# Two-branch layer: mLSTM and index-masked attention, gated projections, residual layer norm

A Trainium2 kernel in Tile, and a series of changes to it. Each change is traced through the code, then its result is given.

The main loop walks the weight tiles `t` from 5 to 112. Each tile is loaded into a `wst` buffer by the SP queue, split into a high part on ACT and a low part on DVE, and multiplied on PE, into a `proj` bank where `product` takes one from `out_bank`; the previous tile's bank is evacuated before each product. In the middle of each product `side` runs the jobs of that slot and then advances every generator in `procs` by one step, in the order in which they were started: attention heads, mLSTM heads and the sample part. Buffers share slots by tag, and a slot passes on when the last reader of its tile is done. `tc.manual_schedule()` keeps the order in which the code issues work, and Tile adds the semaphores between engines.

## The inputs

The reference program's inputs, by name, type and shape:

~~~text
x_prompt: float32 [1, 256, 1024]
x_sample: float32 [1, 32, 1024]
cache_k: float32 [1, 256, 8, 128]
cache_v: float32 [1, 256, 8, 128]
cache_idx_k: float32 [1, 256, 64]
state_C: float32 [1, 4, 256, 256]
state_n: float32 [1, 4, 256]
state_m: float32 [1, 4]
w_in: float32 [1024, 11856]
b_gates: float32 [8]
a_norm_g: float32 [1024]
w_out_a: float32 [1024, 1024]
w_out_b: float32 [1024, 1024]
w_o: float32 [1024, 1024]
rel_bias: float32 [32, 8]
ln_g: float32 [1024]
ln_b: float32 [1024]
~~~

## The kernel

This version passes the check below. Parts that the changes do not touch are left out, as marked.

~~~python
from collections import defaultdict
from contextlib import ExitStack
import numpy as np
import concourse.bass as bass
import concourse.tile as tile
from concourse import mybir
from concourse._compat import with_exitstack
F32 = mybir.dt.float32
F32R = mybir.dt.float32r
BF = mybir.dt.bfloat16
AF = mybir.ActivationFunctionType
OP = mybir.AluOpType
AX = mybir.AxisListType
PSUM = bass.MemoryType.PSUM
DRAM = bass.MemoryType.DRAM
D = 1024
TP = 256
TS = 32
T = TP + TS
KT = D // 128
AH, AD = 4, 256
BH, BD = 8, 128
IH, ID = 8, 64
CHUNK = 64
WARM = 18
MID = 4
FIRST = 5
LEAD = T + 128 * FIRST
CALM = 8
PAST = 256
ALPHA = 2.0 ** 0.25
LN_EPS = 1e-5
HEAD_EPS = 1e-6
NREL = 416
REL0 = 287
RUNS = (8, 12, 16, 23, 32, 46, 64, 91)
MASK = -1e30
NOT_ADMISSIBLE = -3.0e38
TAKEN = -3.39e38
TAKEN_LIMIT = -3.2e38
SIZES = [("qa", 1024), ("ka", 1024), ("va", 1024), ("oa", 1024), ("za", 1024), ("ia", 4), ("fa", 4),
         ("qb", 1024), ("kb", 1024), ("vb", 1024), ("zb", 1024), ("qi", 512), ("ki", 64), ("wi", 8),
         ("ga", 1024), ("gb", 1024)]
START = {}
_o = 0
# ... lines 46 to 48 left out
def tile_order():
    order = [("sm", 0)] + [("qi", j) for j in range(4)]
    for h in range(BH):
        order += [("qb", h), ("kb", h)]
    order += [("vb", k) for k in range(KT)]
    for h in range(AH):
        for n in ("qa", "ka"):
            order += [(n, 2 * h), (n, 2 * h + 1)]
    order += [("va", k) for k in range(KT)]
    order += [("zb", j) for j in range(8)]
    for h in range(AH):
        for j in (2 * h, 2 * h + 1):
            order += [("oa", j), ("za", j)]
    for j in range(8):
        order += [("gb", j), ("wb", j)]
    for j in range(8):
        order += [("ga", j), ("wa", j)]
    order += [("wo", k) for k in range(KT)]
    return order
ORDER = tile_order()
NT = len(ORDER)
POS = {t: i for i, t in enumerate(ORDER)}
def ap_of(t, offset, dims):
    return bass.AP(tensor=t.tensor, offset=t.offset + offset, ap=dims)
@with_exitstack
def body(ctx, tc, a, o):
    nc = tc.nc
    pe, act, dve, pool, sp = nc.tensor, nc.scalar, nc.vector, nc.gpsimd, nc.sync
    P = ctx.enter_context(tc.tile_pool(name="keep", bufs=1))
    ps = ctx.enter_context(tc.tile_pool(name="ps", bufs=1, space=PSUM))
    dr = ctx.enter_context(tc.tile_pool(name="dr", bufs=1, space=DRAM))
    ctx.enter_context(tc.manual_schedule())
    def sb(name, shape, dt=F32, tag=None, bufs=1):
        return P.tile(shape, dt, name=name, tag=tag or name, bufs=bufs)
    def bank(name, n=512):
        return ps.tile([128, 512], F32, name=name, tag="side", bufs=6)
    jobs = defaultdict(list)
    procs = []
    def at(slot, fn, *args):
        jobs[slot].append((fn, args))
    def start(slot, gen):
        at(slot, procs.append, gen)
    store, lazy = {}, {}
    stage = {}
    split = {}
    high = set()
    loaded = set()
    def load_tile(t):
        if t >= NT or t in loaded:
            return
        loaded.add(t)
        stage[t] = sb(f"wst{t}", [128, KT * 128], tag="wst", bufs=8)
        sp.dma_start(stage[t], a["w"][:, t - FIRST])
    def pair(name):
        return (sb(f"wh{name}", [128, KT * 128], F32R, tag="wh", bufs=4),
                sb(f"wl{name}", [128, KT * 128], F32R, tag="wl", bufs=4))
    def split_hi(t):
        if t >= NT or t in high:
            return
        load_tile(t)
        split[t] = pair(t)
        act.copy(split[t][0], stage[t])
        high.add(t)
    def split_lo(t):
        if t >= NT:
            return
        wh, wl = split[t]
        dve.tensor_tensor(wl, stage[t], wh.bitcast(F32), OP.subtract)
    xh = sb("xh", [128, KT, T], F32R)
    xl = sb("xl", [128, KT, T], F32R)
    warm = sb("warm", [128, 256], BF)
    dve.memset(warm, 0.0)
    wp = bank("warm_p")
    def keep_warm(n):
        for _ in range(n):
            pe.matmul(wp[:, :256], lhsT=warm[:, :128], rhs=warm, start=True, stop=True)
    keep_warm(WARM)
    early = sb("early", [128, 2064], tag="v1l")
    bms = early[:, 512:1088].rearrange("p (g t) -> p g t", g=2)
    kiT = early[:, 1088:1376]
    cki = early[:, 1376:1632]
# ... lines 130 to 164 left out
    def bias_table():
        r = rtab
        row = dr.tile([8, 384], F32, name="rrow")
        rows = dr.tile([8, 320], F32, name="rrows")
        scr = dr.tile([128, 8, 384], F32, name="rscr")
        scs = dr.tile([TS, 8, 320], F32, name="rscs")
# ... lines 171 to 211 left out
    def evac_small(p):
        sm = early[:, 1632:1920]
        store["sm"] = sm
        act.copy(sm, p[:, :T])
        at(cur[0] + 1, small_parts)
# ... lines 217 to 231 left out
    def index_weights():
        rows = dr.tile([8, T], F32, name="rwi")
# ... lines 234 to 246 left out
    def gates():
# ... lines 248 to 297 left out
        rows = dr.tile([6, 4, T], F32, name="rgate")
# ... lines 299 to 329 left out
    def evac_qi(j, p):
        act.copy(qis[:, j], p[:, TP:T])
        half = (slice(0, 64), slice(64, 128))
        parts = [(e, slice(t0, t1), slice(c, c + t1 - t0))
                 for e, t0, t1, c in ((0, 64, 128, 128), (0, 128, 256, 0), (1, 64, 256, 192))]
        for e, new, c in parts:
            act.copy(qst[half[e], j, c], p[half[e], new])
        for e, new, c in parts:
            own, other = half[e], half[1 - e]
            dve.tensor_tensor(qst[other, j, c], p[own, new], qst[own, j, c].bitcast(F32), OP.subtract)
    def index():
# ... lines 341 to 400 left out
        dve.memset(acc[0:64, 256 + 64:384], NOT_ADMISSIBLE)
        mk = sb("mk", [128, 384], tag="lg", bufs=3)
        mks = srel[0]
        dve.tensor_scalar(mk, acc, TAKEN_LIMIT, MASK, op0=OP.is_gt, op1=OP.mult)
        dve.tensor_scalar(mks, accs, TAKEN_LIMIT, MASK, op0=OP.is_gt, op1=OP.mult)
        yield
        for h in range(0, 8, 2):
            dve.tensor_tensor(bm[:, h:h + 2], bm[:, h:h + 2], mk[:, None, :].to_broadcast([128, 2, 384]), OP.add)
            if h % 4 == 0:
                yield
        dve.tensor_tensor(bms, bms, mks[:, None, :].to_broadcast([128, 2, T]), OP.add)
        store["masked"] = True
    qbT = sb("qbT", [128, 8, T], tag="a1")
    kbT = sb("kbT", [128, 8, T], tag="a2")
    vn = sb("vn", [128, 2, D], tag="a6")
    vs = sb("vs", [128, 2, 128], tag="v1s")
    xs0 = sb("xs0", [128, KT, TS])
    at(10, lambda: sp.dma_start(xs0, a["first"][:, :, TP:T]))
    cv = sb("cv", [128, 2, D], tag="cv")
    obT = qbT
    def load_cache_k():
        lazy["ckT"] = sb("ckT", [128, 8, PAST], tag="a4")
        sp.dma_start(lazy["ckT"], a["cache_k"])
    at(18, load_cache_k)
    at(22, lambda: sp.dma_start(cv, a["cache_v"]))
    scale = float(np.float32(BD ** -0.5))
    def two_parts(name, src, hi_tag, lo_tag, bufs=1):
        hi, lo = (sb(f"{name}{n}", list(src.shape), F32R, tag=t, bufs=bufs) for n, t in (("h", hi_tag), ("l", lo_tag)))
        act.copy(hi, src)
        dve.tensor_tensor(lo, src, hi.bitcast(F32), OP.subtract)
        return hi, lo
    def three(out, lh, ll, rh, rl, first=True, last=True):
        pe.matmul(out, lhsT=lh, rhs=rh, start=first, stop=False)
        pe.matmul(out, lhsT=lh, rhs=rl, start=False, stop=False)
        pe.matmul(out, lhsT=ll, rhs=rh, start=False, stop=last)
    def sample_logits():
        two = range(2)
        lazy["as"] = q = [bank(f"as{g}") for g in two]
        for c, keys in ((slice(0, 256), lazy["ckT"]), (slice(256, T), kbT[:, :, TP:T])):
            for g in two:
                for i in range(4):
                    h = 4 * g + i
                    pe.matmul(q[g][32 * i:32 * i + 32, c], lhsT=qbT[:, h, TP:T], rhs=keys[:, h], start=True, stop=True)
    def attn_sample():
        while "masked" not in store:
            yield
        two = range(2)
        q = lazy["as"]
        lgs = []
        for g in two:
            lg = sb(f"lgs{g}", [128, 384], tag="lg", bufs=3)[:, :T]
            lgs.append(lg)
            st = sb(f"sts{g}", [128, 4], tag="st", bufs=3)
            dve.scalar_tensor_tensor(lg, q[g][:, :T], scale, bms[:, g], op0=OP.mult, op1=OP.add)
            dve.tensor_reduce(st[:, 0:1], lg, axis=AX.X, op=OP.max, negate=True)
            act.activation(lg, lg, AF.Exp, bias=st[:, 0:1], accum_out=st[:, 2:3])
            dve.reciprocal(st[:, 1:2], st[:, 2:3])
            dve.tensor_scalar(lg, lg, st[:, 1:2], None, op0=OP.mult)
        pts = [sb(f"pst{g}", [128, 384], tag="kw", bufs=2) for g in two]
        for g in two:
            dve.memset(pts[g][:, 256:384], 0.0)
        yield
        yield
        p = [bank(f"aspt{g}") for g in two]
        for g in two:
            for b in two:
                pe.transpose(p[g][:, 128 * b:128 * b + 128], lgs[g][:, 128 * b:128 * b + 128], ident)
        for g in two:
            pe.transpose(p[g][:TS, 256:384], lgs[g][:, 256:T], ident)
        for g in two:
            act.copy(pts[g][:, 0:256], p[g][:, 0:256])
            for i in range(4):
                r = slice(32 * i, 32 * i + 32)
                act.copy(pts[g][r, 256 + 32 * i:288 + 32 * i], p[g][:TS, 256 + 32 * i:288 + 32 * i])
        yield
        q = [bank(f"os{g}") for g in two]
        for g in two:
            for b in range(3):
                for i in range(4):
                    c = slice(128 * (4 * g + i), 128 * (4 * g + i) + 128)
                    pe.matmul(q[g][32 * i:32 * i + 32, 0:128],
                              lhsT=pts[g][:, 128 * b + 32 * i:128 * b + 32 * i + 32],
                              rhs=cv[:, b, c] if b < 2 else vs[:, g], start=(b == 0), stop=(b == 2))
        on = [sb(f"on{g}", [128, 128], tag="ba", bufs=2) for g in two]
        for g in two:
            act.copy(on[g], q[g][:, 0:128])
        yield
        p = bank("ost")
        for g in two:
            pe.transpose(p[:, 128 * g:128 * g + 128], on[g], ident)
        act.copy(obT[:, :, TP:T], p[:, 0:256].rearrange("p (h t) -> p h t", h=8))
    def attn(h):
        while "masked" not in store:
            yield
        bm = store["bm"]
        qh, ql = two_parts(f"q{h}", qbT[:, h, 128:256], "qph", "qpl")
        kh, kl = two_parts(f"k{h}", kbT[:, h, 0:256], "kph", "kpl")
        yield
        q = bank(f"al{h}")
        pe.matmul(q[:, 256:384], lhsT=qbT[:, h, 0:128], rhs=kbT[:, h, 0:128], start=True, stop=True)
        three(q[:, 0:256], qh, ql, kh, kl)
        lg = sb(f"lg{h}", [128, 384], tag="lg", bufs=3)
        st = sb(f"st{h}", [128, 8], tag="st", bufs=3)
        dve.scalar_tensor_tensor(lg, q[:, :384], scale, bm[:, h], op0=OP.mult, op1=OP.add)
        parts = (slice(0, 256), slice(256, 384))
        for i, s in enumerate(parts):
            dve.tensor_reduce(st[:, i:i + 1], lg[:, s], axis=AX.X, op=OP.max, negate=True)
        yield
        for i, s in enumerate(parts):
            act.activation(lg[:, s], lg[:, s], AF.Exp, bias=st[:, i:i + 1], accum_out=st[:, 4 + i:5 + i])
        yield
        dve.reciprocal(st[:, 2:4], st[:, 4:6])
        for i, s in enumerate(parts):
            dve.tensor_scalar(lg[:, s], lg[:, s], st[:, 2 + i:3 + i], None, op0=OP.mult)
        yield
        vh, vl = two_parts(f"v{h}", vn[:, 0, 128 * h:128 * h + 128], "vph", "vpl")
        p = bank(f"apt{h}")
        for i, c in enumerate((256, 0, 128)):
            pe.transpose(p[:, 128 * i:128 * i + 128], lg[:, c:c + 128], ident)
        pt = sb(f"pt{h}", [128, 128], tag="sw", bufs=2)
        ph, pl = (sb(f"pt{n}{h}", [128, 256], F32R, tag="hn", bufs=2) for n in "hl")
        act.copy(ph, p[:, 0:256])
        act.copy(pt, p[:, 256:384])
        dve.tensor_tensor(pl, p[:, 0:256], ph.bitcast(F32), OP.subtract)
        yield
        c = slice(128 * h, 128 * h + 128)
        q = bank(f"av{h}")
        three(q[:, 0:256], vh, vl, ph, pl, last=False)
        pe.matmul(q[:, 128:256], lhsT=vn[:, 1, c], rhs=pt, start=False, stop=True)
        act.copy(obT[:, h, 0:TP], q[:, 0:TP])
    qaT = sb("qaT", [128, 8, T], tag="a3")
    kaT = sb("kaT", [128, 8, T])
    def load_states():
        lazy["stC"] = sb("stC", [128, 4, 2, 257])
        sp.dma_start(lazy["stC"], a["state_C"])
    def load_state():
        lazy["v1h"] = sb("v1h", [128, AH, 2, 258], F32R, tag="cv")
        lazy["v1l"] = sb("v1l", [128, AH, 2, 258], F32R, tag="v1l")
        pool.memset(lazy["v1h"][:, :, :, 256:258].bitcast(F32), 1.0)
        pool.memset(lazy["v1l"][:, :, :, 256:258].bitcast(F32), 0.0)
    at(POS["zb", 7], load_state)
    at(POS["qa", 6], load_states)
    def mlstm(h):
        d = slice(2 * h, 2 * h + 2)
        qh, ql = two_parts(f"qa{h}", qaT[:, d, 0:256], "kw", "kw", 2)
        kh, kl = two_parts(f"ka{h}", kaT[:, d, 0:128], "kph", "kpl")
        yield
        yield
        GT = lazy["GT"]
        s = bank(f"s{h}")
        for kd in range(2):
            three(s[:, 0:256], kh[:, kd], kl[:, kd], qh[:, kd], ql[:, kd], kd == 0, kd == 1)
        for kd in range(2):
            pe.matmul(s[:, 256:384], lhsT=kaT[:, 2 * h + kd, 128:256], rhs=qaT[:, 2 * h + kd, 128:256],
                      start=(kd == 0), stop=(kd == 1))
        sw = sb(f"sw{h}", [128, 384], tag="sw", bufs=2)
        dve.tensor_tensor(sw, s[:, 0:384], wmat[:, h], OP.mult)
        yield
        swh = sb(f"swh{h}", [128, 384], F32R, tag="lg", bufs=3)
        swl = sb(f"swl{h}", [128, 384], F32R, tag="lg", bufs=3)
        act.copy(swh, sw)
        dve.tensor_tensor(swl, sw, swh.bitcast(F32), OP.subtract)
        v1h, v1l = lazy["v1h"][:, h], lazy["v1l"][:, h]
        v = lazy["va"][:, :, 256 * h:256 * h + 256]
        act.copy(v1h[:, :, 0:256], v)
        dve.tensor_tensor(v1l[:, :, 0:256], v, v1h[:, :, 0:256].bitcast(F32), OP.subtract)
        yield
        yield
        num = [bank(f"n{h}{b}") for b in range(2)]
        for lb, c, sb_ in ((0, 0, 0), (1, 128, 0), (1, 256, 1)):
            first, last = sb_ == 0, sb_ == lb
            c = slice(c, c + 128)
            pe.matmul(num[lb][:, :258], lhsT=swh[:, c], rhs=v1h[:, sb_], start=first, stop=False)
            pe.matmul(num[lb][:, :258], lhsT=swh[:, c], rhs=v1l[:, sb_], start=False, stop=False)
            pe.matmul(num[lb][:, :258], lhsT=swl[:, c], rhs=v1h[:, sb_], start=False, stop=last)
        hn = yield from head_norm(h, num, gnat[:, :, 1, h], tag="hn", bufs=2)
        yield
        while "state_done" not in store or cur[0] <= POS["za", 2 * h + 1] + 1:
            yield
        bah, bal = branch_a()
        ba = []
        for vb in range(2):
            p = bank(f"ht{h}{vb}")
            c = slice(128 * vb, 128 * vb + 128)
            for b in range(2):
                pe.transpose(p[:, 128 * b:128 * b + 128], hn[:, b, c], ident)
            ba.append(sb(f"ba{h}{vb}", [128, TP], tag="ba", bufs=2))
            dve.tensor_tensor(ba[vb], p[:, :TP], GT[:, 2 * h + vb, :TP], OP.mult)
        yield
        for vb in range(2):
            j = 2 * h + vb
            act.copy(bah[:, j, :TP], ba[vb])
            dve.tensor_tensor(bal[:, j, :TP], ba[vb], bah[:, j, :TP].bitcast(F32), OP.subtract)
    def k_weighted(h):
        if h == 0:
            lazy["kwh"] = sb("kwh", [128, AH, 2, 256], F32R, tag="a1")
            lazy["kwl"] = sb("kwl", [128, AH, 2, 256], F32R, tag="a3")
        kwh, kwl = lazy["kwh"][:, h], lazy["kwl"][:, h]
        p = bank(f"kt{h}")
        for kd in range(2):
            for b in range(2):
                pe.transpose(p[:, 256 * b + 128 * kd:256 * b + 128 * kd + 128],
                             kaT[:, 2 * h + kd, 128 * b:128 * b + 128], ident)
        for b in range(2):
            k = slice(256 * b, 256 * b + 256)
            act.activation(kwh[:, b], p[:, k], AF.Identity, scale=gnat[:, b, 2, h:h + 1])
            dve.scalar_tensor_tensor(kwl[:, b], p[:, k], gnat[:, b, 2, h:h + 1], kwh[:, b].bitcast(F32),
                                     op0=OP.mult, op1=OP.subtract)
    def state_prompt(h):
        kwh, kwl, v1h, v1l = (lazy[n][:, h] for n in ("kwh", "kwl", "v1h", "v1l"))
        if h == 0:
            lazy["oc"] = sb("oc_all", [128, AH, 2, 257], tag="a6")
        oc = lazy["oc"][:, h]
        for kd in range(2):
            p = ps.tile([128, 512], F32, name=f"c{h}{kd}", tag="proj", bufs=2)
            k = slice(128 * kd, 128 * kd + 128)
            for b in range(2):
                pe.matmul(p[:, :258], lhsT=kwh[:, b, k], rhs=v1h[:, b], start=(b == 0), stop=False)
                pe.matmul(p[:, :258], lhsT=kwh[:, b, k], rhs=v1l[:, b], start=False, stop=False)
                pe.matmul(p[:, :258], lhsT=kwl[:, b, k], rhs=v1h[:, b], start=False, stop=(b == 1))
            act.copy(oc[:, kd], p[:, :257])
            if h == AH - 1:
                act.dma_start(o["C_prompt"][:, h, kd:kd + 1], oc[:, kd:kd + 1])
        if h < AH - 1:
            act.dma_start(o["C_prompt"][:, h], oc)
    def branch_a():
        if "bah" not in lazy:
            lazy["bah"] = sb("bah", [128, 8, T], F32R, tag="a1")
            lazy["bal"] = sb("bal", [128, 8, T], F32R, tag="a6")
        return lazy["bah"], lazy["bal"]
    def head_norm(h, num, emn, **kw):
        n = len(num)
        bs = sb(f"bs{h}", [128, n, 6], tag="bs", bufs=2)
        ag = sb(f"ag{h}", [128, n, 2], tag="ag", bufs=2)
        dd = sb(f"dd{h}", [128, n, 2], tag="dd", bufs=2)
        hn = sb(f"hn{h}", [128, n, 256], **kw)
        for b in range(n):
            dve.bn_stats(bs[:, b], num[b][:, 0:256])
            dve.tensor_copy(dd[:, b, 0:1], num[b][:, 256:257])
            dve.bn_aggr(ag[:, b], bs[:, b])
        d0, d1 = dd[:, :, 0], dd[:, :, 1]
        dve.scalar_tensor_tensor(d1, d0, -1.0, d0, op0=OP.mult, op1=OP.max)
        dve.tensor_tensor(d1, d1, emn, OP.max)
        dve.tensor_mul(d0, d1, d1)
        dve.scalar_tensor_tensor(d0, d0, HEAD_EPS, ag[:, :, 1], op0=OP.mult, op1=OP.add)
        pool.tensor_tensor(d1, d0, mhalf[:, :n], OP.pow)
        yield
        dve.scalar_tensor_tensor(d0, ag[:, :, 0], -1.0, d1, op0=OP.mult, op1=OP.mult)
        for b in range(n):
            act.activation(hn[:, b], num[b][:, 0:256], AF.Identity, bias=dd[:, b, 0:1], scale=dd[:, b, 1:2])
        return hn
    def sample_scores():
        lazy["ss"] = s = bank("ss")
        for h in range(AH):
            for kd in range(2):
                pe.matmul(s[32 * h:32 * h + 32, 0:TS], lhsT=kaT[:, 2 * h + kd, TP:T], rhs=qaT[:, 2 * h + kd, TP:T],
                          start=(kd == 0), stop=(kd == 1))
    def mlstm_sample():
# ... lines 659 to 666 left out
        for h in range(AH):
            r = slice(32 * h, 32 * h + 32)
            dve.tensor_tensor(sw[r, r], s[r, 0:TS], wms[r], OP.mult)
        qs = sb("qs", [128, 8, TS])
        for h in range(AH):
            dve.tensor_tensor(qs[:, 2 * h:2 * h + 2], q3[:, 2 * h:2 * h + 2],
                              qscale[:, h:h + 1, :].to_broadcast([128, 2, TS]), OP.mult)
        yield
        p = bank("vks")
        v1 = sb("v1s", [128, 258], tag="v1s")
        dve.memset(v1[:, 256:258], 1.0)
        for kd in range(2):
            pe.transpose(p[:, 128 * kd:128 * kd + 128], tail[:, kd].rearrange("p h t -> p (h t)"), ident)
        act.copy(v1[:, 0:256], lazy["vas"])
        kw = sb("kws", [128, 258], tag="sw", bufs=2)
        dve.tensor_scalar(kw[:, 0:256], p[:, 0:256], gns[:, 2:3], None, op0=OP.mult)
        yield
        stk = sb("stk", [96, 2, AH, 258], F32R, tag="a6")
        cst_k, cst_v = stk[:, 0, :, 0:256], stk[:, 1]
        hi = [sb(f"hi{i}", [128, 258], F32R, tag="hn", bufs=2) for i in range(2)]
        for i, (src, n) in enumerate(((kw, 256), (v1, 258))):
            act.copy(hi[i][:, :n], src[:, :n])
            for h in range(AH):
                r = slice(32 * h, 32 * h + 32)
                dst = stk[:, i, h, :n]
                lo, hh = ((64, (0, 32)), (32, (0, 64)))[i]
                dve.tensor_tensor(dst[lo:lo + 32], src[r, :n], hi[i][r, :n].bitcast(F32), OP.subtract)
                for c in hh:
                    act.copy(dst[c:c + 32], src[r, :n])
                if h % 2:
                    yield
        num = bank("ns")
        pe.matmul(num[:, :257], lhsT=sw, rhs=v1[:, :257], start=True, stop=False)
        for kd in range(2):
            for h in range(AH):
                pe.matmul(num[32 * h:32 * h + 32, :257], lhsT=qs[:, 2 * h + kd], rhs=stC[:, h, kd],
                          start=False, stop=(kd == 1))
        hn = yield from head_norm("s", [num], gns[:, 1:2])
        yield
        for h in range(AH):
            k, v = cst_k[:, h], cst_v[:, h]
            for kd in range(2):
                p = bank(f"cs{h}{kd}")
                pe.matmul(p[:, :258], lhsT=k[:, 128 * kd:128 * kd + 128], rhs=v, start=True, stop=True)
                dve.scalar_tensor_tensor(stC[:, h, kd], stC[:, h, kd], decb[:, h:h + 1], p[:, :257],
                                         op0=OP.mult, op1=OP.add)
            yield
        store["state_done"] = True
        at(cur[0] + 2, lambda: sp.dma_start(o["C_sample"], stC))
        while cur[0] <= POS["za", 7] + 1:
            yield
        GT = lazy["GT"]
        bah, bal = branch_a()
        p = bank("hts")
        for vb in range(2):
            pe.transpose(p[:, 128 * vb:128 * vb + 128], hn[:, 0, 128 * vb:128 * vb + 128], ident)
        ba = sb("bas", [128, 2, 4, TS], tag="ba", bufs=2)
        for vb in range(2):
            dve.tensor_tensor(ba[:, vb], p[:, 128 * vb:128 * vb + 128].rearrange("p (h t) -> p h t", h=4),
                              GT[:, vb:8:2, TP:T], OP.mult)
        yield
        for vb in range(2):
            act.copy(bah[:, vb:8:2, TP:T], ba[:, vb])
            dve.tensor_tensor(bal[:, vb:8:2, TP:T], ba[:, vb], bah[:, vb:8:2, TP:T].bitcast(F32), OP.subtract)
    mhalf = sb("mhalf", [128, 3])
    at(20, lambda: dve.memset(mhalf, -0.5))
    tmp_sig = {}
    def halves(hi, lo, j, v):
        act.copy(lazy[hi][:, j], v)
        dve.tensor_tensor(lazy[lo][:, j], v, lazy[hi][:, j].bitcast(F32), OP.subtract)
    def natural_copies(dst, p):
        for i in (2, 0, 1, 3):
            act.copy(dst[:, i // 2, 512 * (i % 2):512 * (i % 2) + 512], p[i])
    def evac(t, p):
        n, j = ORDER[t]
        if p is None:
            return
        q = None if n in ("vb", "va") else p[:, :T]
        if n == "sm":
            evac_small(p)
# ... lines 747 to 750 left out
        elif n == "kb":
            act.copy(kbT[:, j], q)
            if j == BH - 1:
                at(t + 3, lambda: sp.dma_start(o["k"], kbT))
        elif n == "vb":
            if j == KT - 1:
                natural_copies(vn, p)
                act.copy(vs, p[4][:, 0:256].rearrange("p (g c) -> p g c", g=2))
                at(t + 5, lambda: sp.dma_start(o["v"][0:TP].rearrange("(b p) c -> p b c", p=128), vn[:, 0:2]))
                for g in range(2):
                    at(t + 5, lambda g=g: sp.dma_start(
                        ap_of(o["v"], TP * D + 512 * g, [[128, 4], [D, TS], [1, 128]]), vs[:, g]))
        elif n == "qa":
            act.copy(qaT[:, j], q)
# ... lines 765 to 808 left out
    def moving(n):
        if n == "wb":
            return lazy["bbh"], lazy["bbl"]
        if n == "wa":
            return lazy["bah"], lazy["bal"]
        return xh, xl
    def product(t, side):
        n, j = ORDER[t]
        if n == "wo":
            natural(t, 0)
            side()
            natural(t, 1)
            return None
        if n in ("vb", "va"):
            return values(t, n, j, side)
        h, l = moving(n)
        wh, wl = split.pop(t)
        p = out_bank(t)
        for k in range(KT):
            if k == MID:
                side()
            c = slice(128 * k, 128 * k + 128)
            pe.matmul(p[:, :T], lhsT=wh[:, c], rhs=h[:, k], start=(k == 0), stop=False)
            pe.matmul(p[:, :T], lhsT=wh[:, c], rhs=l[:, k], start=False, stop=False)
            pe.matmul(p[:, :T], lhsT=wl[:, c], rhs=h[:, k], start=False, stop=(k == KT - 1))
        return p
    def values(t, n, k, side):
# ... lines 836 to 861 left out
        return banks
    def natural(t, rows, columns=(0, 1)):
        k = t - POS["wo", 0]
        if k == 0:
# ... lines 866 to 882 left out
    def out_bank(t):
        if t < FIRST:
            return bank(f"pj{t}")
        return ps.tile([128, 512], F32, name=f"pj{t}", tag="proj", bufs=2)
    def first_products():
        p = [out_bank(t) for t in range(FIRST)]
        for k, (wh, wl) in enumerate(leads):
            for tiles in ((0,), (1, 2, 3, 4)) if k == 0 else (range(FIRST),):
                for w, x in ((wh, xh), (wh, xl), (wl, xh)):
                    for t in tiles:
                        new = slice(CHUNK if ORDER[t][0] == "qi" else 0, T)
                        pe.matmul(p[t][:, new], lhsT=w[:, 128 * t:128 * t + 128], rhs=x[:, k, new],
                                  start=(k == 0 and w is wh and x is xh), stop=(k == KT - 1 and w is wl))
        return p
    def load_tail():
        lazy["xn"] = sb("xn", [128, 2, D], tag="vaT")
        sq = sb("sq", [128, 4, 256], tag="stC")
        lazy["zs"], lazy["gs"], lazy["bs"], lazy["xs"] = (sq[:, i] for i in range(4))
        lazy["bst"] = sb("bst", [128, 2, 2, 6], tag="sg", bufs=3)
        lazy["bss"] = sb("bss", [128, 4, 6])
        sp.dma_start(lazy["xn"], a["x_nat"][0:TP].rearrange("(b p) c -> p b c", p=128))
        sp.dma_start(lazy["xs"], ap_of(a["x_nat"], TP * D, [[256, 4], [D, TS], [1, 256]]))
    def load_affine():
        lazy["z"] = sb("z_", [128, 2, D], tag="xl")
        gb = sb("lngb", [128, 2, D], tag="xh")
        lazy["g"], lazy["b"] = gb[:, 0], gb[:, 1]
        for n, src in (("g", "ln_g"), ("b", "ln_b")):
            sp.dma_start(lazy[n], ap_of(a[src], 0, [[0, 128], [1, D]]))
            for q in range(4):
                sp.dma_start(lazy[n + "s"][32 * q:32 * q + 32], ap_of(a[src], 256 * q, [[0, 32], [1, 256]]))
    at(POS["ga", 3], load_tail)
    at(POS["wo", 0], load_affine)
    def statistics(b, r, records):
        mv = sb(f"mv{b}", [128, 2])
        nr = sb(f"nr{b}", [128, 2])
        dve.bn_aggr(mv[r], records)
        dve.tensor_scalar(mv[r, 1:2], mv[r, 1:2], LN_EPS, None, op0=OP.add)
        pool.tensor_tensor(nr[r, 1:2], mv[r, 1:2], mhalf[r, 0:1], OP.pow)
        return mv, nr
    def finish():
        z, zs, bst, bss = lazy["z"], lazy["zs"], lazy["bst"], lazy["bss"]
        g, be = lazy["g"], lazy["b"]
        def residual(b, c):
            half = slice(512 * c, 512 * c + 512)
            dve.scalar_tensor_tensor(z[:, b, half], lazy["xn"][:, b, half], ALPHA, lazy["yp", b][c],
                                     op0=OP.mult, op1=OP.add)
            dve.bn_stats(bst[:, b, c], z[:, b, half])
        def centred(b):
            mv, nr = statistics(b, slice(0, 128), bst[:, b].rearrange("p a b -> p (a b)"))
            dve.scalar_tensor_tensor(z[:, b], z[:, b], mv[:, 0:1], g, op0=OP.subtract, op1=OP.mult)
            return nr[:, 1:2]
        def scaled(b, rs):
            for c in (slice(0, 512), slice(512, 1024)):
                dve.scalar_tensor_tensor(z[:, b, c], z[:, b, c], rs, be[:, c], op0=OP.mult, op1=OP.add)
        def put(b, c):
            c = slice(512 * c, 512 * c + 512)
            sp.dma_start(o["y"][128 * b:128 * b + 128, c], z[:, b, c])
        late = range(NT - 4, NT)
        for rows in (0, 2, 1):
            for c in range(2 if rows < 2 else 1):
                for t in late if rows < 2 else range(POS["wo", 0], NT):
                    natural(t, rows, (c,))
        for c in range(2):
            residual(0, c)
        rs = centred(0)
        p, = lazy["yp", 2]
        r = slice(96, 128)
        dve.scalar_tensor_tensor(zs, lazy["xs"], ALPHA, p[:, 0:256], op0=OP.mult, op1=OP.add)
        dve.bn_stats(bss[:, 3], zs)
        for q in range(3):
            dve.tensor_copy(bss[r, q], bss[32 * q:32 * q + 32, 3])
        mv, nr = statistics(2, r, bss[r].rearrange("p a b -> p (a b)"))
        for q in range(4):
            pool.tensor_copy(nr[32 * q:32 * q + 32, 0:1], mv[r, 0:1])
        for q in range(3):
            pool.tensor_copy(nr[32 * q:32 * q + 32, 1:2], nr[r, 1:2])
        scaled(0, rs)
        for c in range(2):
            put(0, c)
        residual(1, 0)
        dve.scalar_tensor_tensor(zs, zs, nr[:, 0:1], lazy["gs"], op0=OP.subtract, op1=OP.mult)
        dve.scalar_tensor_tensor(zs, zs, nr[:, 1:2], lazy["bs"], op0=OP.mult, op1=OP.add)
        sp.dma_start(ap_of(o["y"], TP * D, [[256, 4], [D, TS], [1, 256]]), zs)
        residual(1, 1)
        rs = centred(1)
        state_prompt(1)
        scaled(1, rs)
        for c in range(2):
            put(1, c)
        for h in range(2, AH):
            state_prompt(h)
    start(FIRST + 3, index())
    s0 = POS["vb", 7] + 4
    start(s0 - 2, attn_sample())
    for h in range(BH):
        start(s0 + 2 + (5 * h) // 2, attn(h))
    for h in range(AH):
        start(POS["za", 2 * h + 1] - 4, mlstm(h))
    start(POS["zb", 2], mlstm_sample())
    for h in range(AH):
        at(POS["wo", 0] + h, k_weighted, h)
    at(POS["wo", 0] + 3, state_prompt, 0)
    cur = [0]
    def side():
        for fn, args in jobs.pop(cur[0], []):
            fn(*args)
        for g in list(procs):
            if next(g, StopIteration) is StopIteration:
                procs.remove(g)
    def free_from(i):
        n, j = ORDER[i - 8]
        return POS[n, j | 3] if n in ("vb", "va") else 0
    first = first_products()
    for t in (FIRST, FIRST + 1):
        split_hi(t)
        split_lo(t)
    split_hi(FIRST + 2)
    held = {FIRST: (0, 1), FIRST + 1: (2,), FIRST + 2: (3,), FIRST + 3: (4,)}
    for t in range(FIRST, NT - 4):
        cur[0] = t
        for i in range(FIRST, t + 10):
            if free_from(i) <= t:
                load_tile(i)
        if FIRST < t < CALM:
            evac(t - 1, prev)
        for i in held.get(t, ()):
            evac(i, first[i])
        split_hi(t + 3)
        split_lo(t + 2)
        if t >= CALM:
            evac(t - 1, prev)
        prev = product(t, side)
    split_lo(NT - 2)
    split_hi(NT - 1)
    split_lo(NT - 1)
    finish()
    assert not procs and not jobs, (procs, jobs)
def constants():
    cst = np.zeros((128, 160), np.float32)
    i = np.arange(128)
    cst[i, i] = 1.0
    s, l = np.meshgrid(i, i, indexing="ij")
    cst[:, 128:160] = np.tile(np.where(s > l, MASK, 0.0)[:TS, :TS], (4, 1))
    return cst
def pack_weights(x, w_in, w_out_a, w_out_b, w_o):
    first = np.zeros((128, KT, LEAD), np.float32)
    first[:, :, :T] = x.T.reshape(KT, 128, T).transpose(1, 0, 2)
    w = np.zeros((128, NT, KT, 128), np.float32)
    for t, (n, j) in enumerate(ORDER):
        if n == "sm":
            cols = ((0, "ki", 64), (64, "ia", 4), (68, "wi", 8), (96, "fa", 4))
            for at, src, size in cols:
                w[:, t, :, at:at + size] = (w_in[:, START[src]:START[src] + size]
                                            .reshape(KT, 128, size).transpose(1, 0, 2))
            continue
        if n == "wo":
            w[:, t] = w_o[128 * j:128 * j + 128].reshape(128, KT, 128)
            continue
        if n in ("vb", "va"):
            w[:, t] = w_in[128 * j:128 * j + 128, START[n]:START[n] + D].reshape(128, KT, 128)
            continue
        if n in START:
            src, c = w_in, START[n] + 128 * j
        else:
            src, c = {"wa": w_out_a, "wb": w_out_b}[n], 128 * j
        w[:, t] = src[:, c:c + 128].reshape(KT, 128, 128).transpose(1, 0, 2)
    first[:, :, T:] = w[:, :FIRST].transpose(0, 2, 1, 3).reshape(128, KT, 128 * FIRST)
    return first, np.ascontiguousarray(w[:, FIRST:]).reshape(128, NT - FIRST, KT * 128)
def kernel(x_prompt, x_sample, cache_k, cache_v, cache_idx_k, state_C, state_n, state_m,
           w_in, b_gates, a_norm_g, w_out_a, w_out_b, w_o, rel_bias, ln_g, ln_b):
    import concourse.bacc as bacc
    from concourse.bass_utils import run_bass_kernel_spmd
    f = lambda v: np.asarray(v)
    c = np.ascontiguousarray
    x = np.concatenate([f(x_prompt)[0], f(x_sample)[0]], axis=0)
    cst = constants()
    rb = f(rel_bias).T
    st = np.concatenate([f(state_C)[0], f(state_n)[0][:, :, None]], axis=2)
    first, w = pack_weights(x, f(w_in), f(w_out_a), f(w_out_b), f(w_o))
    ins = {
# ... lines 1063 to 1065 left out
        "cst": cst,
        "small": c(np.stack([f(b_gates)[:4], f(b_gates)[4:], f(state_m)[0]], axis=1)),
        "rel_bias": c(np.concatenate([rb, rb[:, 7::-1]], axis=1)),
        "a_norm_g": c(f(a_norm_g).reshape(8, 128).T),
        "cache_idx_k": c(f(cache_idx_k)[0].T),
        "cache_k": c(f(cache_k)[0].transpose(2, 1, 0)),
        "cache_v": c(f(cache_v)[0].reshape(2, 128, D).transpose(1, 0, 2)),
        "state_C": c(st.reshape(4, 2, 128, 257).transpose(2, 0, 1, 3)),
        "ln_g": f(ln_g),
        "ln_b": f(ln_b),
# ... lines 1076 to 1080 left out
    for name, v in ins.items():
        arrays["in_" + name] = v
        a[name] = nc.dram_tensor("in_" + name, v.shape, mybir.dt.from_np(v.dtype), kind="ExternalInput").ap()
    for name, shape in outs.items():
        o[name] = nc.dram_tensor("out_" + name, shape, F32, kind="ExternalOutput").ap()
# ... lines 1086 to 1100 left out
~~~

## The check

Each version is built for the chip and then run in the instruction-level simulator with its race detector on. The run must end, and the outputs must be finite and agree with the reference within bounds. A version can fail by a data race (a PSUM bank conflict among them), a semaphore race, a deadlock, NaN or inf, wrong values, a read of memory that it has not written, or a refusal by the build. The simulator fills memory that was never written with NaN and refuses most reads of bytes that still belong to an earlier tile. Tile gives a tile its slot at its first write; tiles of one tag take their slots in the order in which the code first writes them, while other ready work may be reordered; a deadlock over slots is found when the kernel is built.

## Change 1, to the kernel above

~~~diff
--- before.py
+++ after.py
@@ -88,6 +88,11 @@
         jobs[slot].append((fn, args))
     def start(slot, gen):
         at(slot, procs.append, gen)
+    quads = tuple(slice(32 * i, 32 * i + 32) for i in range(4))
+    def carry(out, turned, rows):
+        for i in rows:
+            for k in range(4):
+                pool.tensor_copy(out(quads[k], quads[i]), turned(quads[i], quads[k]))
     store, lazy = {}, {}
     stage = {}
     split = {}
@@ -575,36 +580,46 @@
             pe.matmul(num[lb][:, :258], lhsT=swl[:, c], rhs=v1h[:, sb_], start=False, stop=last)
         hn = yield from head_norm(h, num, gnat[:, :, 1, h], tag="hn", bufs=2)
         yield
+        turned = qaT[:, d, 0:TP] if h < AH - 1 else sb("ht", [128, 2, 256], tag="kw", bufs=2)
+        for b in range(2):
+            dve.transpose(turned[:, b], hn[:, b])
+        turned = turned.rearrange("p b (v k) -> p v b k", v=2)
+        hT = hn.rearrange("p v (b k) -> p v b k", b=2)
+        carry(lambda p, c: hT[p, :, :, c], lambda p, c: turned[p, :, :, c], range(4))
+        yield
+        yield
         while "state_done" not in store or cur[0] <= POS["za", 2 * h + 1] + 1:
             yield
         bah, bal = branch_a()
         ba = []
         for vb in range(2):
-            p = bank(f"ht{h}{vb}")
-            c = slice(128 * vb, 128 * vb + 128)
-            for b in range(2):
-                pe.transpose(p[:, 128 * b:128 * b + 128], hn[:, b, c], ident)
             ba.append(sb(f"ba{h}{vb}", [128, TP], tag="ba", bufs=2))
-            dve.tensor_tensor(ba[vb], p[:, :TP], GT[:, 2 * h + vb, :TP], OP.mult)
+            dve.tensor_tensor(ba[vb], hn[:, vb], GT[:, 2 * h + vb, :TP], OP.mult)
         yield
         for vb in range(2):
             j = 2 * h + vb
             act.copy(bah[:, j, :TP], ba[vb])
             dve.tensor_tensor(bal[:, j, :TP], ba[vb], bah[:, j, :TP].bitcast(F32), OP.subtract)
+    def k_natural():
+        for h in range(AH):
+            k = kaT[:, 2 * h:2 * h + 2, 0:TP]
+            turned = sb(f"kn{h}", [128, 2, TP], tag="kw", bufs=2)
+            for i in range(2):
+                dve.transpose(turned[:, i], k[:, i])
+            turned = turned.rearrange("p d (b k) -> p b d k", b=2)
+            kn = k.rearrange("p b (d k) -> p b d k", d=2)
+            for i in range(4):
+                carry(lambda p, c: kn[p, :, :, c], lambda p, c: turned[p, :, :, c], (i,))
+                yield
     def k_weighted(h):
         if h == 0:
             lazy["kwh"] = sb("kwh", [128, AH, 2, 256], F32R, tag="a1")
             lazy["kwl"] = sb("kwl", [128, AH, 2, 256], F32R, tag="a3")
         kwh, kwl = lazy["kwh"][:, h], lazy["kwl"][:, h]
-        p = bank(f"kt{h}")
-        for kd in range(2):
-            for b in range(2):
-                pe.transpose(p[:, 256 * b + 128 * kd:256 * b + 128 * kd + 128],
-                             kaT[:, 2 * h + kd, 128 * b:128 * b + 128], ident)
         for b in range(2):
-            k = slice(256 * b, 256 * b + 256)
-            act.activation(kwh[:, b], p[:, k], AF.Identity, scale=gnat[:, b, 2, h:h + 1])
-            dve.scalar_tensor_tensor(kwl[:, b], p[:, k], gnat[:, b, 2, h:h + 1], kwh[:, b].bitcast(F32),
+            k = kaT[:, 2 * h + b, 0:TP]
+            act.activation(kwh[:, b], k, AF.Identity, scale=gnat[:, b, 2, h:h + 1])
+            dve.scalar_tensor_tensor(kwl[:, b], k, gnat[:, b, 2, h:h + 1], kwh[:, b].bitcast(F32),
                                      op0=OP.mult, op1=OP.subtract)
     def state_prompt(h):
         kwh, kwl, v1h, v1l = (lazy[n][:, h] for n in ("kwh", "kwl", "v1h", "v1l"))
@@ -979,6 +994,7 @@
     for h in range(AH):
         start(POS["za", 2 * h + 1] - 4, mlstm(h))
     start(POS["zb", 2], mlstm_sample())
+    start(POS["gb", 6], k_natural())
     for h in range(AH):
         at(POS["wo", 0] + h, k_weighted, h)
     at(POS["wo", 0] + 3, state_prompt, 0)
~~~

The change replaces the PE transposes of `hn` in `mlstm` and of `kaT` in `k_weighted` with DVE block transposes followed by Pool quadrant copies through `carry`, adding yields in `mlstm` and a generator `k_natural`. Two things are to be checked: whether `k_natural` finishes each head of `kaT` before `k_weighted` reads it, and whether `bas` takes its `ba` slot only after the slot's earlier readers are issued.

`start(POS["gb", 6], k_natural())` is slot 89, since `gb` tile j stands at 77 + 2j. The generator yields four times per head, so its 16 steps fill slots 89 to 104. `k_weighted` runs at `POS["wo", 0] + h`, from slot 109. Every head of `kaT` is turned before it is scaled.

`mlstm(2)` starts at `POS["za", 5] - 4`, slot 68. Nine yields now precede its `ba` writes, so they fall in slot 77, where its gate (73) is open, and take both slots of tag `ba`. The copies and subtracts that read them come one step later, in slot 78.

`mlstm_sample` leaves `while cur[0] <= POS["za", 7] + 1` in slot 78 too. It started in slot 55, so `side` advances it first, and the DVE write of `bas` is issued ahead of head 2's `dve.tensor_tensor(bal[:, j, :TP], ...)`. `bas` waits for a `ba` slot; the slot waits for that subtract; the subtract stands behind `bas` on DVE, a strict FIFO by the Trainium skill's PSUM page. The circle closes: a deadlock over slots at build.

Verdict: it deadlocks.

Result: the version deadlocked.

~~~text
DeadlockException: Deadlock detected!
Tile bas_3777 (needed by I-3778, InstTensorTensor from kernel.py::740) is waiting for a slot of tag 'ba' of pool 'keep' (bufs=2); all of that tag's slots are held by ba20_3711, ba21_3713.
Tile wst89_3855 (needed by I-3856, InstDMACopy from kernel.py::106) is waiting for a slot of tag 'wst' of pool 'keep' (bufs=8); all of that tag's slots are held by wst81_3442, wst82_3482, wst83_3547, wst84_3597, wst85_3656, wst86_3688, wst87_3753, wst88_3799.
Tile pj80_3863 (needed by I-3864, InstMatmult from kernel.py::846) is waiting for a slot of tag 'proj' of pool 'ps' (bufs=2); all of that tag's slots are held by pj78_3761, pj79_3807.
If the tiles on a line above must be live at the same time, raise bufs= for their tag or give some of them another tag.
  line 1102, in kernel: with tile.TileContext(nc) as tc:
~~~

## Change 2, to the kernel above

~~~diff
--- before.py
+++ after.py
@@ -88,6 +88,11 @@
         jobs[slot].append((fn, args))
     def start(slot, gen):
         at(slot, procs.append, gen)
+    quads = tuple(slice(32 * i, 32 * i + 32) for i in range(4))
+    def carry(out, turned, rows):
+        for i in rows:
+            for k in range(4):
+                pool.tensor_copy(out(quads[k], quads[i]), turned(quads[i], quads[k]))
     store, lazy = {}, {}
     stage = {}
     split = {}
@@ -574,37 +579,46 @@
             pe.matmul(num[lb][:, :258], lhsT=swh[:, c], rhs=v1l[:, sb_], start=False, stop=False)
             pe.matmul(num[lb][:, :258], lhsT=swl[:, c], rhs=v1h[:, sb_], start=False, stop=last)
         hn = yield from head_norm(h, num, gnat[:, :, 1, h], tag="hn", bufs=2)
+        turned = qaT[:, d, 0:TP] if h < AH - 1 else sb("ht", [128, 2, 256], tag="kw", bufs=2)
+        for b in range(2):
+            dve.transpose(turned[:, b], hn[:, b])
+        turned = turned.rearrange("p b (v k) -> p v b k", v=2)
+        hT = hn.rearrange("p v (b k) -> p v b k", b=2)
+        carry(lambda p, c: hT[p, :, :, c], lambda p, c: turned[p, :, :, c], range(4))
+        yield
         yield
         while "state_done" not in store or cur[0] <= POS["za", 2 * h + 1] + 1:
             yield
         bah, bal = branch_a()
         ba = []
         for vb in range(2):
-            p = bank(f"ht{h}{vb}")
-            c = slice(128 * vb, 128 * vb + 128)
-            for b in range(2):
-                pe.transpose(p[:, 128 * b:128 * b + 128], hn[:, b, c], ident)
             ba.append(sb(f"ba{h}{vb}", [128, TP], tag="ba", bufs=2))
-            dve.tensor_tensor(ba[vb], p[:, :TP], GT[:, 2 * h + vb, :TP], OP.mult)
+            dve.tensor_tensor(ba[vb], hn[:, vb], GT[:, 2 * h + vb, :TP], OP.mult)
         yield
         for vb in range(2):
             j = 2 * h + vb
             act.copy(bah[:, j, :TP], ba[vb])
             dve.tensor_tensor(bal[:, j, :TP], ba[vb], bah[:, j, :TP].bitcast(F32), OP.subtract)
+    def k_natural():
+        for h in range(AH):
+            k = kaT[:, 2 * h:2 * h + 2, 0:TP]
+            turned = sb(f"kn{h}", [128, 2, TP], tag="kw", bufs=2)
+            for i in range(2):
+                dve.transpose(turned[:, i], k[:, i])
+            turned = turned.rearrange("p d (b k) -> p b d k", b=2)
+            kn = k.rearrange("p b (d k) -> p b d k", d=2)
+            for i in range(4):
+                carry(lambda p, c: kn[p, :, :, c], lambda p, c: turned[p, :, :, c], (i,))
+                yield
     def k_weighted(h):
         if h == 0:
             lazy["kwh"] = sb("kwh", [128, AH, 2, 256], F32R, tag="a1")
             lazy["kwl"] = sb("kwl", [128, AH, 2, 256], F32R, tag="a3")
         kwh, kwl = lazy["kwh"][:, h], lazy["kwl"][:, h]
-        p = bank(f"kt{h}")
-        for kd in range(2):
-            for b in range(2):
-                pe.transpose(p[:, 256 * b + 128 * kd:256 * b + 128 * kd + 128],
-                             kaT[:, 2 * h + kd, 128 * b:128 * b + 128], ident)
         for b in range(2):
-            k = slice(256 * b, 256 * b + 256)
-            act.activation(kwh[:, b], p[:, k], AF.Identity, scale=gnat[:, b, 2, h:h + 1])
-            dve.scalar_tensor_tensor(kwl[:, b], p[:, k], gnat[:, b, 2, h:h + 1], kwh[:, b].bitcast(F32),
+            k = kaT[:, 2 * h + b, 0:TP]
+            act.activation(kwh[:, b], k, AF.Identity, scale=gnat[:, b, 2, h:h + 1])
+            dve.scalar_tensor_tensor(kwl[:, b], k, gnat[:, b, 2, h:h + 1], kwh[:, b].bitcast(F32),
                                      op0=OP.mult, op1=OP.subtract)
     def state_prompt(h):
         kwh, kwl, v1h, v1l = (lazy[n][:, h] for n in ("kwh", "kwl", "v1h", "v1l"))
@@ -713,7 +727,7 @@
             yield
         store["state_done"] = True
         at(cur[0] + 2, lambda: sp.dma_start(o["C_sample"], stC))
-        while cur[0] <= POS["za", 7] + 1:
+        while cur[0] <= POS["za", 7] + 2:
             yield
         GT = lazy["GT"]
         bah, bal = branch_a()
@@ -979,6 +993,7 @@
     for h in range(AH):
         start(POS["za", 2 * h + 1] - 4, mlstm(h))
     start(POS["zb", 2], mlstm_sample())
+    start(POS["gb", 6], k_natural())
     for h in range(AH):
         at(POS["wo", 0] + h, k_weighted, h)
     at(POS["wo", 0] + 3, state_prompt, 0)
~~~

The change replaces the PE transposes of `hn` and `kaT` with DVE block transposes and Pool copies, adds `k_natural`, and starts the last part of `mlstm_sample` one slot later. Two things are to be checked: whether `bas` and the `ba` tiles of `mlstm` take their slots after earlier readers are issued, and whether `kaT` is overwritten only after its last untransposed read and before `k_weighted`.

`mlstm(h)` starts in slot 60 + 4h and writes its `ba` tiles in its ninth step, reading them in the tenth: slots 76 and 77 for head 2, 80 and 81 for head 3. `bas` is written in slot 79, after `while cur[0] <= POS["za", 7] + 2`, and read in slot 80, where `side` advances `mlstm_sample` before `mlstm(3)`. Each pair of slots has its readers issued before the next write. `state_done` is stored by slot 70, since the passing kernel would otherwise write four `ba` tiles of heads 0 and 1 in one slot; so head 0 is read before head 1 writes in 72.

`mlstm(3)` last reads `kaT` in slot 74; `sample_scores` reads only columns `TP:T`. `k_natural` runs in slots 89 to 104, and `k_weighted` from 109. Tag `kw` holds too: `ht` is written in slot 78, after PE has read head 3's `qa` parts in 74, and the Pool reads of each `kn` tile are issued before the next head's tile is written. The Trainium skill's VectorE page says the DVE transpose works per 32×32 block; `carry` moves block (i, k) to (k, i), completing it. `turned` holds the copy while Pool overwrites the source. Hence `kaT` has tokens on partitions, as `gnat` does, and `hn[:, vb]` has channels, as `GT` does.

Verdict: it passes the check.

Result: the version passed the check.

## Change 3, on top of change 2

~~~diff
--- before.py
+++ after.py
@@ -579,6 +579,7 @@
             pe.matmul(num[lb][:, :258], lhsT=swh[:, c], rhs=v1l[:, sb_], start=False, stop=False)
             pe.matmul(num[lb][:, :258], lhsT=swl[:, c], rhs=v1h[:, sb_], start=False, stop=last)
         hn = yield from head_norm(h, num, gnat[:, :, 1, h], tag="hn", bufs=2)
+        yield
         turned = qaT[:, d, 0:TP] if h < AH - 1 else sb("ht", [128, 2, 256], tag="kw", bufs=2)
         for b in range(2):
             dve.transpose(turned[:, b], hn[:, b])
@@ -592,8 +593,12 @@
         bah, bal = branch_a()
         ba = []
         for vb in range(2):
+            p = bank(f"ht{h}{vb}")
+            c = slice(128 * vb, 128 * vb + 128)
+            for b in range(2):
+                pe.transpose(p[:, 128 * b:128 * b + 128], hn[:, b, c], ident)
             ba.append(sb(f"ba{h}{vb}", [128, TP], tag="ba", bufs=2))
-            dve.tensor_tensor(ba[vb], hn[:, vb], GT[:, 2 * h + vb, :TP], OP.mult)
+            dve.tensor_tensor(ba[vb], p[:, :TP], GT[:, 2 * h + vb, :TP], OP.mult)
         yield
         for vb in range(2):
             j = 2 * h + vb
~~~

The change adds a yield after `head_norm` in `mlstm` and forms `ba` from PE transposes of `hn` into a side bank, keeping the DVE transposes and `carry`. Two things are to be checked: whether the product with `GT` receives `hn` with channels on partitions and tokens along the free dimension, and whether the later `ba` writes keep a slot order that `bas` can follow.

Before the gate, `dve.transpose` turns the 32×32 blocks of `hn` into `turned`, and `carry` writes block (i, k) back to place (k, i) of `hT`, a view of `hn`. From then on `hn[:, vb]` holds channels 128vb to 128vb + 127 on partitions and 256 tokens along the free axis, the axes of `GT[:, 2 * h + vb, :TP]`.

The new `pe.transpose(p[:, 128 * b:128 * b + 128], hn[:, b, c], ident)` takes channels of half b and tokens of block vb and exchanges them again. Row r of `p` is token 128vb + r, and its columns are the 256 channels. The product then pairs token 128vb + r, channel f with the gate of channel 128vb + r, token f. `bah` and `bal` take this in columns `:TP`, and `moving("wa")` feeds it to the output: the prompt rows of `y` are wrong. The sample columns come from `bas` and are untouched.

The slots stay in order: head 2 writes `ba` in slot 77 and reads it in 78, `bas` is written in 79 and read in 80, and head 3 writes in 81.

Verdict: it gives wrong values.

Result: the version gave wrong values.

~~~text
output 0 (1, 256, 1024): relative error 5.421e-01 (under 2e-2 is asked for); farthest at (0, 21, 445): 6.538954257965088 for -7.898266792297363
output 1 (1, 32, 1024): relative error 1.064e-06 (under 2e-2 is asked for); farthest at (0, 28, 46): 8.518880844116211 for 8.51890754699707
output 2 (1, 256, 8, 128): relative error 5.897e-07 (under 2e-2 is asked for); farthest at (0, 117, 7, 24): -2.309293508529663 for -2.3092880249023438
output 3 (1, 256, 8, 128): relative error 5.890e-07 (under 2e-2 is asked for); farthest at (0, 7, 7, 5): -0.9925287365913391 for -0.9925239086151123
output 4 (1, 256, 64): relative error 5.751e-07 (under 2e-2 is asked for); farthest at (0, 46, 0): 2.2736172676086426 for 2.2736124992370605
[cut]
~~~

## Change 4, on top of change 2

~~~diff
--- before.py
+++ after.py
@@ -579,13 +579,6 @@
             pe.matmul(num[lb][:, :258], lhsT=swh[:, c], rhs=v1l[:, sb_], start=False, stop=False)
             pe.matmul(num[lb][:, :258], lhsT=swl[:, c], rhs=v1h[:, sb_], start=False, stop=last)
         hn = yield from head_norm(h, num, gnat[:, :, 1, h], tag="hn", bufs=2)
-        turned = qaT[:, d, 0:TP] if h < AH - 1 else sb("ht", [128, 2, 256], tag="kw", bufs=2)
-        for b in range(2):
-            dve.transpose(turned[:, b], hn[:, b])
-        turned = turned.rearrange("p b (v k) -> p v b k", v=2)
-        hT = hn.rearrange("p v (b k) -> p v b k", b=2)
-        carry(lambda p, c: hT[p, :, :, c], lambda p, c: turned[p, :, :, c], range(4))
-        yield
         yield
         while "state_done" not in store or cur[0] <= POS["za", 2 * h + 1] + 1:
             yield
~~~

The change removes from `mlstm` the DVE transposes of `hn`, the `carry` copies and one yield, leaving the product of `hn[:, vb]` with `GT` as it is. Two things are to be checked: whether the `ba` slots are still claimed and released in a workable order with `bas`, and whether `hn[:, vb]` and `GT` have the same axes on partitions and free dimension when multiplied.

`mlstm(3)` starts in slot 72. Seven yields now precede its `ba` writes, so they come in slot 79, with its gate (77) open. `mlstm_sample` leaves `while cur[0] <= POS["za", 7] + 2` in slot 79 as well and, started in slot 55, is advanced first. Head 2 wrote in 75 and was read in 76, so both `ba` slots are free: `bas` takes one, and head 3's first tile takes the other.

Head 3's second tile finds none. The readers of `bas` and of the first tile are issued in slot 80, among them the DVE subtracts into `bal`. `tc.manual_schedule()` keeps the order in which the code issues work, so the second tile's `dve.tensor_tensor` stands ahead of those subtracts on DVE. It waits for a slot, the slots wait for the subtracts, and the subtracts wait behind it: a deadlock at build.

There is a second fault. `hn[:, vb]` now has tokens on partitions and 256 channels along the free axis, while `GT` has channels on partitions and tokens along it. That would spoil values, but the build stops before anything is computed.

Verdict: it deadlocks.

Result: the version deadlocked.

~~~text
DeadlockException: Deadlock detected!
Tile wst90_3823 (needed by I-3824, InstDMACopy from kernel.py::106) is waiting for a slot of tag 'wst' of pool 'keep' (bufs=8); all of that tag's slots are held by wst82_3454, wst83_3515, wst84_3561, wst85_3606, wst86_3642, wst87_3703, wst88_3739, wst89_3782.
Tile ba31_3768 (needed by I-3769, InstTensorTensor from kernel.py::589) is waiting for a slot of tag 'ba' of pool 'keep' (bufs=2); all of that tag's slots are held by ba30_3766, bas_3763.
Tile pj82_3863 (needed by I-3864, InstMatmult from kernel.py::838) is waiting for a slot of tag 'proj' of pool 'ps' (bufs=2); all of that tag's slots are held by pj80_3790, pj81_3830.
If the tiles on a line above must be live at the same time, raise bufs= for their tag or give some of them another tag.
  line 1094, in kernel: with tile.TileContext(nc) as tc:
~~~
